# A change to a kernel

A Trainium2 kernel in raw Bass. Each change is traced through the code before it is run; then its result is given, and at the end why.

## The inputs

From the reference program:

~~~python
D_MODEL = 1024
BATCH = 1
SEQ = 256
DEPTH = 2
HEAD_DIM = 64
HG_HEADS = 4
HG_WIDTH = HG_HEADS * HEAD_DIM
HG_CHUNK = 64
ATT_HEADS = 8
ATT_KV_HEADS = 2
ATT_WIDTH = ATT_HEADS * HEAD_DIM
ATT_KV_WIDTH = ATT_KV_HEADS * HEAD_DIM
WINDOW = 128
ROPE_THETA = 10000.0
SG_GROUPS = 4
SG_WIDTH = SG_GROUPS * HEAD_DIM
SG_CHUNK = 128
MIX_WIDTH = HG_WIDTH + ATT_WIDTH + SG_WIDTH
IN_SPLITS = (HG_WIDTH, HG_WIDTH, HG_WIDTH, HG_WIDTH,
             ATT_WIDTH, ATT_KV_WIDTH, ATT_KV_WIDTH,
             SG_WIDTH, SG_WIDTH)
IN_WIDTH = sum(IN_SPLITS)
D_FF = 2816
PLE_DIM = 256
N_NORMS = 8
EPS = 1e-6
MASK_VALUE = -1e30
LB_FLOOR = 1e-30
N_META = 16
N_A_LAYERS = DEPTH // 2
N_B_LAYERS = DEPTH - N_A_LAYERS
CONV_W = 3
N_HEADS = 8
QK_NOPE_DIM = 128
QK_ROPE_DIM = 64
V_DIM = 128
Q_RANK = 384
KV_RANK = 256
Q_BLOCK = 128
N_GROUPS = 8
EXPERTS_PER_GROUP = 8
N_EXPERTS = N_GROUPS * EXPERTS_PER_GROUP
TOP_K_IN_GROUP = 2
D_EXPERT = 256
EXPERT_BLOCK = 128
NORM_EPS = 1e-6
def setup_inputs(seed=0):
    out = dict(first_inputs(seed))
    for name, value in second_inputs(seed + 1).items():
        if name != "x":
            out[name + "_2"] = value
    return out
def setup_inputs(seed=0):
    import zlib
    import numpy as np
    out = dict(_drawn_inputs(seed))
    spreads = {}
    factors = {'attn_sinks': 4.041,
     'norm_mix_g_2': 3.59,
     'norm_ffn_g_2': 3.805,
     'kv_norm_g_2': 8.0,
     'ckv_norm_g_2': 8.0,
     'cq_norm_g_2': 8.0,
     'final_norm_g_2': 2.827}
    for name, (base, spread) in spreads.items():
        noise = np.random.default_rng([zlib.crc32(name.encode()), seed]).standard_normal(out[name].shape)
        drawn = base * np.exp(spread * noise) if base else spread * noise
        out[name] = __import__('jax').numpy.asarray(drawn.astype(out[name].dtype))
    for name, factor in factors.items():
        out[name] = (out[name] * factor).astype(out[name].dtype)
    return out
~~~

## The kernel

This version passes the check below. Parts that the changes do not touch are left out, as marked.

~~~python
from contextlib import ExitStack
import numpy as np
import concourse.bass as bass
from concourse import mybir
F32 = mybir.dt.float32
I32 = mybir.dt.int32
ALU = mybir.AluOpType
ACT = mybir.ActivationFunctionType
AX = mybir.AxisListType
P = 128
D = 1024
KD = D // P
# ... lines 13 to 118 left out
class Semaphores:
    def __init__(self, sem):
# ... lines 121 to 136 left out
        self.h_upd = sem("h_upd")
# ... lines 138 to 193 left out
        self.const2_loaded = sem("const2_loaded")
# ... lines 195 to 210 left out
class MoeSemaphores:
    def __init__(self, sem):
# ... lines 213 to 219 left out
        self.xgT_ready = sem("xgT_ready")
# ... lines 221 to 229 left out
        self.added = sem("added")
def build(nc, A, out):
    ctx = ExitStack()
    with ctx:
        def sb(name, shape, dt=F32):
            return ctx.enter_context(nc.sbuf_tensor(name, shape, dt))
        S = Semaphores(lambda name: ctx.enter_context(nc.semaphore(name)))
# ... lines 237 to 249 left out
        PS = ctx.enter_context(nc.psum_tensor("PS", [P, 8, 512], F32))
        rowsf = rows[:, :, :].rearrange("p a b -> p (a b)")
        const2 = rowsf[:, 0:NCONST2]
        xT2 = rowsf[:, 1024:1024 + KD * T2].rearrange("p (k t) -> p k t", k=KD)
        def cst(name):
            o, n = CONST_AT[name]
            return const2[:, o:o + n] if name in SECOND else const[:, o:o + n]
        ident = cst("ident")
        row_at, n_rows2 = row_starts({k: A[k].shape for k in ROWS2})
# ... lines 259 to 328 left out
        def first_tables(pool):
            g_, settle = nc.gpsimd, pool.drain
            pool.wait_ge(S.small_loaded, SMALL_LOADS)
            pool.wait_ge(S.const2_loaded, 16)
# ... lines 333 to 345 left out
            for k, dst, quarter in ((k1, rope_sin, 0.0), (k2, rope_cos, np.pi / 2)):
# ... lines 347 to 354 left out
                if k is k1:
# ... lines 356 to 378 left out
        def tile2(v):
            return v.rearrange("p (a b) -> p a b", a=2)
# ... lines 381 to 383 left out
        x_in = A["x"].rearrange("o (t p) d -> p (o t) d", p=P)
# ... lines 385 to 396 left out
        M = [MoeSemaphores(lambda name: ctx.enter_context(nc.semaphore(f"moe{i}_{name}"))) for i in range(DEPTH)]
# ... lines 398 to 465 left out
        def mla_weights(sp, groups):
# ... lines 467 to 472 left out
            load(0, ring[:, 0, 0:3072], A["mla_dkv"], 2)
            load(1, ring[:, 1, 0:3072], A["mla_dq"], 2)
            load(2, ring[:, 2, 0:4096], A["mla_ukv"], 2)
            sp.wait_ge(M[0].dn_used, groups * 2 * GROUP)
            load(3, ring[:, 3, 0:4608], A["mla_uq"], 3)
            sp.wait_ge(S.mla_down_done, 6)
            wo = A["w_o_2"][0].rearrange("(k p) f -> p k f", p=P)
# ... lines 480 to 497 left out
        def mla_pe(pe):
# ... lines 499 to 507 left out
            def down(w, src, m, bank):
                for k in range(KD):
                    last = mm(PS[:, bank, 0:T2], lhsT=w[:, k, m * P:(m + 1) * P], rhs=src[:, k, :], start=k == 0, stop=k == KD - 1)
# ... lines 511 to 570 left out
            def scores(s):
# ... lines 572 to 581 left out
                if p is None:
# ... lines 583 to 595 left out
            def probs_turn(s):
                (t, p), b = STEPS[s], bank_set(s)
                pe.wait_ge(S.xn_ready, PROBS0 + s + 1)
                if p is None:
# ... lines 600 to 608 left out
            def outputs(s):
                (t, p), b = STEPS[s], bank_set(s)
                pe.wait_ge(S.mla_probsT, s + 1)
                if p is None:
# ... lines 613 to 677 left out
        KV_ITEMS = NH2 + 6
# ... lines 679 to 681 left out
        def mla_act(act):
            a_ = nc.scalar
            act.dma_start(rope_rows_, A["mla_rope"].rearrange("p (a b) -> p a b", a=2)).then_inc(S.const2_loaded, 16)
# ... lines 685 to 690 left out
            for m in range(5):
                bank = m if m < 2 else 2 + m
                act.wait_ge(S.mla_down_done, m + 1 if m < 2 else m + 2)
                a_.activation(latsq[:, m, :], PS[:, bank, 0:T2], ACT.Square).then_inc(S.mla_lat_copied, 1)
                if m == 1:
                    router_loads(act, 1)
            item = 0
            def copy(dst, w, cols_):
                nonlocal item
                bank = item % 4 if item < KV_ITEMS else 4 + (item - KV_ITEMS) % 2
                act.wait_ge(S.mla_products, item + 1)
                a_.activation(dst, PS[0:w, bank, 0:cols_], ACT.Copy).then_inc(S.mla_copied, 1)
# ... lines 703 to 712 left out
            def exps(s):
                (t, p), b = STEPS[s], 2 * (s % 4)
                act.wait_ge(S.mla_masked, s + 1)
                if p is None:
# ... lines 717 to 723 left out
            def probs_copied(s):
                (t, p), b = STEPS[s], bank_set(s)
                act.wait_ge(S.mla_probs_turned, s + 1)
                if p is None:
# ... lines 728 to 732 left out
            def outputs_copied(s):
                (t, p), b = STEPS[s], bank_set(s)
                act.wait_ge(S.mla_pv, s + 1)
                if p is None:
# ... lines 737 to 758 left out
            act.dma_start(rows[:, 3, :], A["final_norm_g_2"].unsqueeze(0).to_broadcast([P, D])).then_inc(S.final_loaded, 16)
        def mla_vec(dve):
# ... lines 761 to 785 left out
            dve.wait_ge(S.const2_loaded, 48)
            dve.wait_ge(S.mla_down_done, 3)
            def turned_by(tmp, bank):
                v_.tensor_tensor(tmp[:, 0, :], PS[:, bank, 0:T2], rope_rows_[:, 0, :], ALU.mult)
                for j in range(4):
                    a, b = 32 * j, 32 * (j ^ 1)
                    v_.tensor_tensor(tmp[a:a + 32, 1, :], PS[b:b + 32, bank, 0:T2], rope_rows_[a:a + 32, 1, :], ALU.mult)
# ... lines 793 to 818 left out
            def masked(s):
                (t, p), b, c = STEPS[s], bank_set(s), 2 * (s % 4)
                dve.wait_ge(S.mla_scores, s + 1)
                if p is None:
# ... lines 823 to 841 left out
            def scaled(s):
                (t, p), c = STEPS[s], 2 * (s % 4)
                dve.wait_ge(S.mla_probs, s + 1)
                if p is None:
# ... lines 846 to 875 left out
        def second_weights(sp, load):
            bcu = A["conv_w_in_2"][0].rearrange("(k p) f -> p k f", p=P)
# ... lines 878 to 880 left out
            w = A["conv_w_out_2"][0].rearrange("(k p) f -> p k f", p=P)
            sp.wait_ge(S.h_upd, 9)
# ... lines 883 to 890 left out
        def experts(sp, i):
            def part(e, j, n):
                src = A["expert_parts"][i][e]
# ... lines 894 to 927 left out
        def h2_copied(b, turned_at, t, n, bank, gain):
            act = nc.scalar
            act.wait_ge(S.h2_turned, H2_TURNED[b] + turned_at)
            for k in range(4):
                last = act.activation(xT[:, 4 * n + k, xcol(t)], PS[:, bank, k * P:(k + 1) * P], ACT.Copy,
                                      scale=gain[:, 4 * n + k:4 * n + k + 1])
            last.then_inc(S.h2T_act, 1)
        def h2_square(b, half_at, t, n):
            act = nc.scalar
            if half_at is not None:
# ... lines 938 to 940 left out
        def meta_copied(dve, b, turned_at, bank, outs):
            dve.wait_ge(S.h2_turned, H2_TURNED[b] + turned_at)
            for dst, gain in outs:
                last = nc.vector.tensor_tensor(dst[:, :, 0:META], PS[:, bank, 0:KD * META].rearrange("p (k w) -> p k w", w=META),
# ... lines 945 to 954 left out
        def h2_turn(b, t, n, bank, half_at):
# ... lines 956 to 958 left out
            if t == 2:
                for k in range(KD):
                    last = pe.transpose(PS[:, bank, k * META:(k + 1) * META], h[0:META, 2, k * P:(k + 1) * P], ident[0:META, 0:META])
            else:
                for k in range(4):
                    last = pe.transpose(PS[:, bank, k * P:(k + 1) * P], h[:, t, (4 * n + k) * P:(4 * n + k + 1) * P], ident)
            last.then_inc(S.h2_turned, 1)
        def meta_strips(src, w):
            for n in range(2):
                for c in range(2):
                    for j in range(4):
                        last = nc.tensor.matmul(PS[32 * j:32 * j + 32, 4 + n, :], lhsT=src[:, 2 * j + c, 0:32], rhs=w(n, 2 * j + c),
                                                start=c == 0, stop=c == 1)
                        if n == c == 1:
                            last.then_inc(S.strips_done, 1)
        def meta_fold(i, bank):
            pe = nc.tensor
            pe.wait_ge(S.const2_loaded, 32)
            pe.wait_ge(S.strips_copied, i + 1)
            for n in range(2):
                last = pe.matmul(PS[0:META, bank + n, :], lhsT=cst("fold"), rhs=strips[:, n, :], start=True, stop=True)
            last.then_inc(S.out_done, 1)
        def conv_projection(pe):
            mm = nc.tensor.matmul
            def products(t, n, ks):
                for k in ks:
                    last = mm(PS[:, 2 * t + n, :], lhsT=convT[:, k, xcol(t)], rhs=conv_out(n, k), start=k == 0, stop=k == KD - 1)
                return last
            for n in range(2):
                products(0, n, range(KD - 1))
            pe.wait_ge(S.conv_ready, KD)
            for n in range(2):
                products(0, n, [KD - 1]).then_inc(S.out_done, 1)
            meta_strips(convT, conv_out)
            products(1, 0, range(KD)).then_inc(S.out_done, 1)
            meta_fold(0, 6)
            for n in range(2):
                h2_turn(1, 0, n, n, n + 1)
            products(1, 1, range(4))
            h2_turn(1, 2, 0, 6, 4)
            h2_turn(1, 1, 0, 2, 3)
            products(1, 1, range(4, KD)).then_inc(S.out_done, 1)
        def router_products(pe, i):
            b = 2 * i + 1
            def logits(t, ks=range(KD)):
                r = META if t == 2 else P
                for k in ks:
                    last = nc.tensor.matmul(PS[0:r, 4, t * (NG + NE):(t + 1) * (NG + NE)], lhsT=xT[:, k, xcol(t)], rhs=wr[:, k, :],
                                            start=k == 0, stop=k == KD - 1)
                return last
            pe.wait_ge(M[i].router_loaded, 48)
            pe.wait_ge(S.h2T_act, H2T_ACT[b] + 2)
            logits(0)
            pe.wait_ge(S.h2T_vec, H2T_VEC[b] + 1)
            logits(2)
            pe.wait_ge(S.h2T_act, H2T_ACT[b] + 3)
            h2_turn(b, 1, 1, 3, 5)
            logits(1, range(4))
            pe.wait_ge(S.h2T_vec, H2T_VEC[b] + 2)
            logits(1, range(4, KD)).then_inc(M[i].pe_step, 1)
        def out_act(act, i, gain):
            b = 2 * i + 1
            act.wait_ge(S.strips_done, 4 * i + 4)
            nc.scalar.activation(strips, PS[:, 4:6, :], ACT.Copy).then_inc(S.strips_copied, 1)
            for n in range(2):
                h2_square(b, n + 1, 0, n)
            for n in range(2):
                h2_copied(b, n + 1, 0, n, 2 * i + n, gain)
            h2_square(b, 3, 1, 0)
            h2_square(b, 4, 2, 0)
            h2_copied(b, 4, 1, 0, 2 - 2 * i, gain)
            h2_square(b, 5, 1, 1).then_inc(S.h2_sq, 1)
        OUT_BANK = [{(0, 0): 0, (0, 1): 1, (1, 0): 2, (1, 1): 3}, {(0, 0): 6, (0, 1): 7, (1, 0): 6, (1, 1): 7}]
        FOLD_BANK = [6, 0]
        def out_added(dve, i, count, t, n):
            dve.wait_ge(S.out_done, 5 * i + count)
            c = slice(512 * n, 512 * n + 512)
            nc.vector.tensor_tensor(h[:, t, c], h[:, t, c], PS[:, OUT_BANK[i][t, n], :], ALU.add).then_inc(S.h2_half, 1)
        def out_vec(dve, i, gain):
            if i == 0:
                out_added(dve, i, 1, 0, 0)
                out_added(dve, i, 2, 0, 1)
            out_added(dve, i, 3, 1, 0)
            dve.wait_ge(S.out_done, 5 * i + 4)
            f = FOLD_BANK[i]
            nc.vector.tensor_tensor(tile2(h[0:META, 2, :]), tile2(h[0:META, 2, :]), PS[0:META, f:f + 2, :], ALU.add).then_inc(S.h2_half, 1)
            meta_copied(dve, 2 * i + 1, 3, 6, [(xT, gain)])
            out_added(dve, i, 5, 1, 1)
# ... lines 1047 to 1055 stand in the diff
            for t in range(2):
                act.wait_ge(S.h_half, 16 * DEPTH + 2 * t + 2)
# ... lines 1058 to 1063 stand in the diff
            for t in range(2):
                act.wait_ge(S.h2_half, H2_HALF[4] + t + 1)
                a_.activation(xn[:, t, :], h[:, t, :], ACT.Square, scale=1.0 / 32, accum_out=ssq[:, 0, t:t + 1]).then_inc(S.h2_sq, 1)
        def router_loads(act, i):
            with nc.allow_non_contiguous_dma(reason="short rows"):
                act.dma_start(wr[:, :, 0:NG], A["w_grp_2"][i].rearrange("(k p) f -> p k f", p=P)).then_inc(M[i].router_loaded, 16)
                act.dma_start(gk, A["norm_ffn_g_2"][i].rearrange("(p k) -> p k", k=KD)).then_inc(M[i].router_loaded, 16)
            act.dma_start(wr[:, :, NG:], A["w_exp_2"][i].rearrange("(k p) f -> p k f", p=P)).then_inc(M[i].router_loaded, 16)
        def moe_act(act, i, r):
            a_ = nc.scalar
            out_act(act, i, cols("norm_ffn_g_2", 8, 8 * i))
            act.wait_ge(S.rstd_ready, r + 1)
            act.drain()
            for t in range(3):
                w = META if t == 2 else P
                last = a_.activation(xn[0:w, t, :].rearrange("p (k c) -> p k c", k=KD),
                                     h[0:w, t, :].rearrange("p (c k) -> p k c", k=KD), ACT.Copy, scale=rs[0:w, t:t + 1])
            last.then_inc(S.xn2_ready, 1)
            act.wait_ge(M[i].vec_step, 1)
            a_.activation(r8[2], r8[1], ACT.Exp).then_inc(M[i].act_step, 1)
            act.wait_ge(M[i].vec_step, 2)
            a_.activation(r1[4], r1[3], ACT.Exp).then_inc(M[i].act_step, 1)
            act.wait_ge(M[i].routed, 1)
            groups = act.value_load(ng[0:1, 0:1], min_val=NE // GROUP, max_val=MAX_GROUPS)
            act.sem_inc(M[i].y_copied, 2)
            act.preload_act_table_set("silu_and_others")
            with act.Fori(0, groups) as g:
                act.wait_ge(gu_used[i][1], g * GROUP + GROUP)
                act.wait_ge(M[i].hidden, g + 1)
                a_.activation(sl, PS[:, 2, 0:DE], ACT.Silu).then_inc(M[i].silu, 1)
                act.wait_ge(M[i].hid_turned, g + 1)
                a_.activation(weightsT, PS[:, 4, 0:T2], ACT.Copy)
                a_.activation(hidT, PS[:, 3, 0:2 * P].rearrange("p (f c) -> p f c", f=2), ACT.Copy).then_inc(M[i].hidT_ready, 1)
                for n in range(2):
                    act.wait_ge(M[i].dn_used, g * 2 * GROUP + GROUP * (n + 1))
                    a_.activation(ysb[:, 512 * n:512 * n + 512], PS[:, 4 + n, :], ACT.Copy).then_inc(M[i].y_copied, 1)
        def second_vec(dve, rstd):
            v_, settle = nc.vector, dve.drain
            v_.memset(zp[:, :, 0:2], 0.0)
            gain = cols("norm_mix_g_2", 8)
            meta_copied(dve, 0, 3, 4, [(xT, gain)])
            last_quarter(dve, 0, 5, gain)
            h2_rstd(dve, 0, 28)
            for t in range(3):
                w = META if t == 2 else P
                last = v_.tensor_scalar(diag3[0:w, t, 0:w], ident[0:w, 0:w], rs[0:w, t:t + 1], None, ALU.mult)
            last.then_inc(S.diag_ready, 1)
            dve.wait_ge(S.r_done, 3 * DEPTH + 1)
            v_.tensor_copy(rb3, PS[:, 7, 0:T2])
            settle()
            v_.tensor_tensor(rb3sq, rb3, rb3, ALU.mult)
            settle()
            for x in range(KD):
                b = x % 2
                dve.wait_ge(S.conv_products, x + 1)
                v_.tensor_tensor(cb[:, b, 1, :], PS[:, 3 * b + 1, 0:T2], rb3sq, ALU.mult)
                v_.tensor_tensor(cb[:, b, 0, :], PS[:, 3 * b, 0:T2], rb3, ALU.mult)
                settle()
                v_.tensor_tensor(zp[:, b, 2:], cb[:, b, 1, :], PS[:, 3 * b + 2, 0:T2], ALU.mult)
                settle()
                w = [cols("conv_w_2", 1, 8 * k + x) for k in range(3)]
                v_.tensor_scalar(cy[:, b, :], zp[:, b, 0:T2], w[0], None, ALU.mult)
                settle()
                for k in (1, 2):
                    v_.scalar_tensor_tensor(cy[:, b, :], zp[:, b, k:k + T2], w[k], cy[:, b, :], ALU.mult, ALU.add)
                    settle()
                v_.tensor_tensor(convT[:, x, :], cy[:, b, :], cb[:, b, 0, :], ALU.mult).then_inc(S.conv_ready, 1)
            moe_vec(dve, 0, 29)
            mla_vec(dve)
            moe_vec(dve, 1, 33)
            for t in range(2):
                dve.wait_ge(S.h2_sq, 5 + t)
                v_.tensor_scalar(ms[:, t:t + 1], ssq[:, 0, t:t + 1], EPS, None, ALU.add).then_inc(S.ms_ready, 1)
            dve.wait_ge(S.final_loaded, 128)
            for t in range(2):
                dve.wait_ge(S.rstd_ready, 35 + t)
                v_.scalar_tensor_tensor(xn[:, t, :], h[:, t, :], rs[:, t:t + 1], rows[:, 3, :], ALU.mult, ALU.mult).then_inc(S.out_ready, 1)
        def moe_vec(dve, i, r):
            v_, settle = nc.vector, dve.drain
            dve.wait_ge(S.const2_loaded, 32)
# ... lines 1144 to 1171 left out
                w = META if t == 2 else P
                v_.tensor_scalar(lg2[0:w, t, :], PS[0:w, 4, t * (NG + NE):(t + 1) * (NG + NE)], rs[0:w, t:t + 1], None, ALU.mult)
            settle()
            gl8 = lg2[:, :, 0:NG]
            v_.tensor_reduce(r1[0], gl8, AX.X, ALU.max)
            settle()
            v_.tensor_tensor(r8[1], gl8, b8(r1[0]), ALU.subtract).then_inc(M[i].vec_step, 1)
            first_of(r8[3], gl8, r1[0], r8[0], r1[1])
            settle()
            tmp = e1.rearrange("p t (e g) -> p t e g", e=8)
            v_.tensor_tensor(tmp, lg2[:, :, NG:].rearrange("p t (g e) -> p t e g", g=NG),
                             r8[3].unsqueeze(2).to_broadcast([P, 3, 8, 8]), ALU.mult)
            settle()
            v_.tensor_reduce(r8[4], tmp, AX.X, ALU.add)
            settle()
            v_.tensor_reduce(r1[1], r8[4], AX.X, ALU.max)
            settle()
            first_of(r8[5], r8[4], r1[1], r8[0], r1[2])
            settle()
            v_.scalar_tensor_tensor(r8[6], r8[5], -1e30, r8[4], ALU.mult, ALU.add)
            settle()
            v_.tensor_reduce(r1[2], r8[6], AX.X, ALU.max)
            settle()
            v_.tensor_tensor(r1[3], r1[2], r1[1], ALU.subtract).then_inc(M[i].vec_step, 1)
            first_of(r8[7], r8[6], r1[2], r8[0], r1[5])
            v_.tensor_tensor(r8[8], r8[3], b8(cst("valid")), ALU.mult)
            settle()
            for dst, one in ((e1, r8[5]), (e2, r8[7])):
                v_.tensor_tensor(dst.rearrange("p t (g e) -> p t g e", g=NG), r8[8].unsqueeze(3).to_broadcast([P, 3, 8, 8]),
                                 one.unsqueeze(2).to_broadcast([P, 3, 8, 8]), ALU.mult)
            settle()
            v_.tensor_tensor(msel, e1, e2, ALU.add)
            settle()
            v_.tensor_tensor(sums[:, 3, :], msel[:, 0, :], msel[:, 1, :], ALU.add)
            settle()
            v_.tensor_tensor(sums[:, 4, :], sums[:, 3, :], msel[:, 2, :], ALU.add).then_inc(M[i].vec_step, 1)
            v_.tensor_tensor(tab, e12, first_slot.unsqueeze(1).unsqueeze(1).to_broadcast([P, 2, 3, NE]), ALU.mult)
            settle()
            v_.tensor_reduce(slot6, tab, AX.X, ALU.add)
            settle()
            rank = PS[:, 6, 0:192].rearrange("p (t e) -> p t e", t=3).unsqueeze(1).to_broadcast([P, 2, 3, NE])
            dve.wait_ge(M[i].pe_step, 2)
            v_.tensor_tensor(tab, e12, rank, ALU.mult)
            settle()
            v_.tensor_reduce(rank6, tab, AX.X, ALU.add)
            settle()
            v_.tensor_scalar(over6, rank6, float(BLK), float(BLK * MAX_BLOCKS), ALU.is_ge, ALU.mult)
            v_.tensor_tensor(pos.rearrange("p (a t) -> p a t", a=2), rank6, slot6, ALU.add)
            settle()
            v_.tensor_tensor(pos.rearrange("p (a t) -> p a t", a=2), pos.rearrange("p (a t) -> p a t", a=2), over6, ALU.add)
            settle()
            first_selection()
            cnt = PS[:, 6, 192:256]
            v_.tensor_tensor(thr, cnt.unsqueeze(2).to_broadcast([P, NE, 8]),
                             cst("block_starts").unsqueeze(1).to_broadcast([P, NE, 8]), ALU.is_gt)
            settle()
            v_.tensor_reduce(nextra, thr, AX.X, ALU.add)
            settle()
            v_.tensor_tensor_scan(xend, cst("ones")[:, 0:NE], nextra, 0.0, ALU.mult, ALU.add)
            settle()
            v_.tensor_tensor(dg, xend, ident[:, 0:NE], ALU.mult)
            v_.tensor_scalar(cmpk, iota[:, 0:8], float(GROUP), xend[:, NE - 1:NE], ALU.mult, ALU.is_lt)
            settle()
            v_.tensor_reduce(endcol, dg, AX.X, ALU.add)
            v_.tensor_reduce(ngf, cmpk, AX.X, ALU.add)
            settle()
            v_.tensor_scalar(cmpe[0:NE, :], iota[0:NE, 0:32], endcol[0:NE, :], None, ALU.is_ge).then_inc(M[i].vec_step, 1)
            v_.tensor_scalar(ngf, ngf, float(NE // GROUP), None, ALU.add)
            v_.tensor_copy(eid[:, 0:NE], iota[:, 0:NE])
            settle()
            v_.tensor_copy(ng, ngf)
            v_.tensor_scalar(ng_last, ngf, -1.0, None, ALU.add)
            v_.tensor_tensor(xstart, xend, nextra, ALU.subtract)
            def selection():
                v_.tensor_scalar(pos, pos, -float(P), None, ALU.add)
                settle()
                first_selection()
            def weights():
                for t in range(3):
                    v_.tensor_scalar(weights_[:, t, :], iota, pos[:, t:t + 1], wgt[0][:, t:t + 1], ALU.is_equal, ALU.mult)
# ... lines 1252 to 1262 stand in the diff
                    dve.wait_ge(M[i].selected, 2 * n + half + 1)
                    v_.tensor_tensor(xgT[:, ks], PS[:, half, :].rearrange("p (k w) -> p k w", w=P),
                                     gk[:, ks].unsqueeze(2).to_broadcast([P, HALF, P]), ALU.mult).then_inc(M[i].xgT_ready, 1)
            gathered(0, 0)
            dve.wait_ge(M[i].pe_step, 3)
            v_.tensor_scalar(eid[:, NE:NE + 32], PS[:, 7, 0:32], float(NE - 1), None, ALU.min).then_inc(M[i].routed, 1)
            dve.wait_ge(M[i].act_step, 2)
            v_.tensor_reduce(r1[6], r8[2], AX.X, ALU.add)
            v_.tensor_scalar(r1[7], r1[4], 1.0, None, ALU.add)
            settle()
            v_.tensor_tensor(r1[6], r1[6], r1[7], ALU.mult)
            settle()
            v_.reciprocal(wgt[0], r1[6])
            settle()
            v_.tensor_tensor(wgt[1], wgt[0], r1[4], ALU.mult)
            gathered(0, 1)
            v_.memset(ysb, 0.0)
            v_.memset(weightsT, 0.0)
            settle()
            dve.sem_inc(M[i].hidden, 1)
            dve.sem_inc(M[i].added, 1)
            v_.scalar_tensor_tensor(extra_slot, xstart, float(BLK), first_slot, ALU.mult, ALU.subtract)
            settle()
            v_.tensor_scalar(extra_slot, extra_slot, float(BLK * (NE - 1)), None, ALU.add)
            settle()
            v_.tensor_tensor(tab, e12, extra_slot.unsqueeze(1).unsqueeze(1).to_broadcast([P, 2, 3, NE]), ALU.mult)
            v_.tensor_scalar(over6, rank6, float(BLK), None, ALU.is_ge)
            settle()
            v_.tensor_reduce(extra6, tab, AX.X, ALU.add)
            v_.tensor_tensor(pos.rearrange("p (a t) -> p a t", a=2), rank6, slot6, ALU.add)
            settle()
            v_.tensor_tensor(extra6, extra6, over6, ALU.mult)
            settle()
            v_.tensor_tensor(pos.rearrange("p (a t) -> p a t", a=2), pos.rearrange("p (a t) -> p a t", a=2), extra6, ALU.add)
            settle()
            dve.wait_ge(M[i].routed, 1)
            groups = dve.value_load(ng[0:1, 0:1], min_val=NE // GROUP, max_val=MAX_GROUPS)
            final = dve.value_load(ng_last[0:1, 0:1], min_val=NE // GROUP - 1, max_val=MAX_GROUPS - 1)
            dve.wait_ge(S.xn2_ready, i + 1)
            def group(g, is_last):
                dve.wait_ge(M[i].y_copied, 2 * g + 2)
# ... lines 1304 to 1315 stand in the diff
                group(g, False)
            group(final, True)
            for t, banks in ((0, 6), (1, 0), (2, 2))[0:3 - i]:
                dve.wait_ge(M[i].combined, 3 * groups + t + 1)
                if i == 0 and t < 2:
                    for n in range(2):
                        c = slice(512 * n, 512 * n + 512)
                        v_.tensor_tensor(h[:, t, c], h[:, t, c], PS[:, banks + n, :], ALU.add).then_inc(S.h2_half, 1)
                else:
                    w = META if t == 2 else P
                    v_.tensor_tensor(tile2(h[0:w, t, :]), tile2(h[0:w, t, :]), PS[0:w, banks:banks + 2, :],
                                     ALU.add).then_inc(S.h2_half, 1)
        def second_pe(pe, loaded, dense):
            mm = nc.tensor.matmul
            for u, (t, n) in enumerate(((0, 0), (0, 1), (2, 0), (1, 0), (1, 1))):
                if t < 2:
                    pe.wait_ge(S.h_half, 16 * DEPTH + 2 * t + n + 1)
                h2_turn(0, t, n, 2 * t + n, None)
            pe.wait_ge(S.h2T_act, 3)
            pe.wait_ge(S.h2T_vec, 2)
            for x in range(KD):
                slot, j, b = x // 2, x % 2, x % 2
                w = ring[:, slot, :].rearrange("p (s k f) -> p s k f", s=3, k=KD)
                if j == 0:
                    loaded(16, slot)
                if x >= 2:
                    pe.wait_ge(S.conv_ready, x - 1)
                for s in range(3):
                    for k in range(KD):
                        last = mm(PS[:, 3 * b + s, 0:T2], lhsT=w[:, s, k, j * P:(j + 1) * P], rhs=xT[:, k, :],
                                  start=k == 0, stop=k == KD - 1)
                    if x == 0 and s == 1:
                        pe.wait_ge(S.diag_ready, 3 * DEPTH + 1)
                        for t in range(3):
                            r = META if t == 2 else P
                            spread_ = mm(PS[:, 7, xcol(t)], lhsT=cst("ones")[0:r, :], rhs=diag3[0:r, t, 0:r], start=True, stop=True)
                        spread_.then_inc(S.r_done, 1)
                last.then_inc(S.conv_products, 1)
                if j == 1:
                    pe.drain().then_inc(slot_free[0][slot], 1)
            pe.wait_ge(S.final_loaded, 112)
            pe.wait_ge(S.conv_ready, KD - 1)
            conv_projection(pe)
            router_products(pe, 0)
            moe_pe(pe, 0)
            mla_pe(pe)
            router_products(pe, 1)
            moe_pe(pe, 1)
        def dense_rows(src, w, bank, t, width, kk, at=0):
            rows_ = META if t == 2 else P
            for k in range(kk):
                last = nc.tensor.matmul(PS[0:rows_, bank, at:at + width], lhsT=src[:, k, xcol(t)], rhs=w[:, k, 0:width],
                                        start=k == 0, stop=k == kk - 1)
            return last
        def moe_pe(pe, i):
            mm = nc.tensor.matmul
            def warm(n):
                for _ in range(n):
                    mm(PS[:, 5, :], lhsT=ident, rhs=const[:, WARM:WARM + 512], start=True, stop=True)
            warm(9)
            pe.wait_ge(M[i].vec_step, 3)
            mm(PS[:, 6, 192:256], lhsT=cst("ones"), rhs=sums[:, 4, :], start=True, stop=True)
            mm(PS[:, 6, 0:64], lhsT=cst("before"), rhs=msel[:, 0, :], start=True, stop=True)
            mm(PS[:, 6, 64:192], lhsT=cst("before"), rhs=sums[:, 1:3, :], start=True, stop=False)
            last = mm(PS[:, 6, 64:192], lhsT=cst("ones"), rhs=sums[:, 0:4:3, :], start=False, stop=True)
            last.then_inc(M[i].pe_step, 1)
            warm(4)
            def select(n, half):
                if half == 0:
                    pe.wait_ge(M[i].onehot_ready, n)
                for k in range(HALF * half, HALF * half + HALF):
                    for t in range(3):
                        w = META if t == 2 else P
                        last = mm(PS[:, half, (k % HALF) * P:(k % HALF + 1) * P], lhsT=xn[0:w, t, k * P:(k + 1) * P],
                                  rhs=onehot[0:w, t, :], start=t == 0, stop=t == 2)
                last.then_inc(M[i].selected, 1)
            pe.wait_ge(S.xn2_ready, i + 1)
            select(1, 0)
            pe.wait_ge(M[i].vec_step, 4)
            mm(PS[:, 7, 0:32], lhsT=cst("ones")[0:NE, :], rhs=cmpe[0:NE, :], start=True, stop=True).then_inc(M[i].pe_step, 1)
            select(1, 1)
# ... lines 1397 to 1406 stand in the diff
                    last = mm(PS[0:w, bank + c, :], lhsT=weightsT[:, P * t:P * t + w], rhs=ysb[:, c * 512:(c + 1) * 512],
                              start=True, stop=True)
                last.then_inc(M[i].combined, 1)
            gu = [ring[:, j, 0:2 * PART].rearrange("p (k w) -> p k w", k=KD) for j in range(GROUP)]
            def hidden_turn(g):
                pe.wait_ge(M[i].hidden, g + 2)
                for f in range(2):
                    last = nc.tensor.transpose(PS[:, 3, f * P:(f + 1) * P], hid2[:, f * P:(f + 1) * P], ident)
                pe.wait_ge(M[i].weights_ready, g + 1)
                for t in range(3):
                    w = META if t == 2 else P
                    last = nc.tensor.transpose(PS[:, 4, P * t:P * t + w], weights_[0:w, t, :], ident[0:w, 0:w])
                last.then_inc(M[i].hid_turned, 1)
            def group(g, is_last):
                for half in range(2):
                    pe.wait_ge(M[i].xgT_ready, 2 * g + half + 1)
                    pe.wait_ge(gu_loaded[i][half], g * 64 + 64)
                    for k in range(HALF * half, HALF * half + HALF):
                        for j in range(GROUP):
                            last = mm(PS[BLK * j:BLK * (j + 1), 2, :], lhsT=xgT[:, k, j * BLK:(j + 1) * BLK],
                                      rhs=gu[j][:, k, :], start=k == 0, stop=k == KD - 1)
# ... lines 1428 to 1435 stand in the diff
                    combine(g, 1)
                    select(g + 2, 1)
                    combine(g, 2)
                hidden_turn(g)
                pe.wait_ge(M[i].hidT_ready, g + 1)
                pe.wait_ge(M[i].dn_loaded, g * 64 + 64)
                for n in range(2):
                    for f in range(2):
                        for j in range(GROUP):
                            w = ring[:, j, 4096:6144].rearrange("p (f n) -> p f n", f=2)
                            last = mm(PS[BLK * j:BLK * (j + 1), 4 + n, :], lhsT=hidT[:, f, j * BLK:(j + 1) * BLK],
                                      rhs=w[:, f, n * 512:(n + 1) * 512], start=f == 0, stop=f == 1)
                            if f == 1:
                                last.then_inc(M[i].dn_used, 1)
            with pe.Fori(0, final) as g:
                group(g, False)
            group(final, True)
            for t, bank in ((0, 6), (1, 0), (2, 2))[0:3 - i]:
                combine(groups, t, bank)
        @block.sync
        def _(sp):
            sp.dma_start(const[:, 0:CONST_FIRST], A["const_table"][:, 0:CONST_FIRST]).then_inc(S.const_loaded, 16)
            sp.dma_start(gT1[:, :], A["norm_gains"].rearrange("l n (k c) -> (l n k) c", c=P)).then_inc(S.const_loaded, 16)
            sp.dma_start(h[:, 0:2, :], x_in).then_inc(S.h_loaded, 16)
            def load(use, slot, parts):
                assert len(parts) == 3
                sp.wait_ge(unit_free[slot], use + 1)
                for dst, src in parts:
                    sp.dma_start(dst, src).then_inc(unit_loaded[slot], 16)
            def load_first(parts):
                for (dst, src), counted in zip(parts, (unit_loaded[0], unit_loaded[0], S.final_loaded)):
                    sp.dma_start(dst, src).then_inc(counted, 16)
            def kparts(slot, w, c0, n, splits=(0, 3, 6, 8)):
                dst = slot_w(slot, KD, n)
                src = w.rearrange("o (k p) f -> p (o k) f", p=P)
                return [(dst[:, a:b, :], src[:, a:b, c0:c0 + n]) for a, b in zip(splits, splits[1:])]
            def ff_parts(slot, gu, down, u):
                g = gu.rearrange("o (k p) f -> p (o k) f", p=P)
                v = ring[:, slot, 0:4096].rearrange("p (s k f) -> p s k f", s=2, k=KD)
                dn = ring[:, slot, 4096:6144].rearrange("p (j n) -> p j n", j=2)
                return [(v[:, 0], g[:, :, bass.ds(u * 256, 256)]),
                        (v[:, 1], g[:, :, bass.ds(u * 256 + D_FF, 256)]),
                        (dn, down[:, bass.ds(u * 256, 256), :].rearrange("o (j p) n -> p (o j) n", p=P))]
            def ffn(l, u0, gu, down):
                gu, down = A[gu][bass.ds(l, 1)], A[down][bass.ds(l, 1)]
                first = l == u0 == 0
                if first:
                    load_first(ff_parts(0, gu, down, 0))
                    for u in range(1, SLOTS):
                        load(0, u, ff_parts(u, gu, down, u))
                with sp.Fori(int(first), FF_UNITS // SLOTS) as it:
                    for j in range(SLOTS):
                        load(USES * l + it + (u0 + j) // SLOTS, (u0 + j) % SLOTS,
                             ff_parts((u0 + j) % SLOTS, gu, down, SLOTS * it + j))
                for u in range(SLOTS * (FF_UNITS // SLOTS), FF_UNITS):
                    load(USES * l + (u0 + u) // SLOTS, (u0 + u) % SLOTS,
                         ff_parts((u0 + u) % SLOTS, gu, down, u))
            for l in range(DEPTH):
                ffn(l, U_FFN1, "ffn1_gate_up", "ffn1_down")
                for i, (c0, n) in enumerate(IN_COLS):
                    u = U_IN + i
                    load(USES * l + u // SLOTS, u % SLOTS,
                         kparts(u % SLOTS, A["w_in"][bass.ds(l, 1)], c0, n))
                for i in range(2):
                    u = U_OUT + i
                    load(USES * l + u // SLOTS, u % SLOTS,
                         kparts(u % SLOTS, A["w_out_rows"][bass.ds(l, 1)], 512 * i, 512))
                ffn(l, U_FFN2, "ffn2_gate_up", "ffn2_down")
                s = U_PLE % SLOTS
                proj = A["ple_proj"][bass.ds(l, 1)].rearrange("o (k p) n -> p (o k) n", p=P)
                load(USES * l + U_PLE // SLOTS, s, [
                    (ring[:, s, 0:D], proj[:, 0, :]), (ring[:, s, D:2 * D], proj[:, 1, :]),
                    (ring[:, s, 2 * D:2 * D + 512].rearrange("p (t d) -> p t d", t=2),
                     A["p"][bass.ds(l, 1), 0].rearrange("o (t p) d -> p (o t) d", p=P))])
                for i in range(2):
                    u = U_PLE + 1 + i
                    load(USES * l + u // SLOTS, u % SLOTS,
                         kparts(u % SLOTS, A["ple_gate"][bass.ds(l, 1)], 512 * i, 512))
            second_weights(sp, load)
            for t in range(2):
# ... lines 1516 to 1519 left out
        def _(pool):
# ... lines 1521 to 1528 left out
            for l in range(DEPTH):
                pool.wait_ge(S.h_upd, 4 * l + 1)
# ... lines 1531 to 1533 left out
                for i in range(4):
                    nc_.dma_start(rows[:, i, :], A["norm_gains"][bass.ds(l, 1), 2 * i + 1, :].to_broadcast([P, D])).then_inc(S.rows_loaded, 16)
                nc_.dma_start(sgw[:, :, :], A["sg_spatial_w"][bass.ds(l, 1)].rearrange("o g t s -> t (o g) s")).then_inc(S.rows_loaded, 16)
                with nc.allow_non_contiguous_dma(reason="512 words"):
                    nc_.dma_start(sgb[:, :], A["sg_spatial_b"][bass.ds(l, 1)].rearrange("o g t -> t (o g)")).then_inc(S.rows_loaded, 16)
                nc_.dma_start(lng[:, :], A["sg_ln_gain"][bass.ds(l, 1), :].to_broadcast([P, 256])).then_inc(S.rows_loaded, 16)
                nc_.dma_start(hgn[:, :], A["hgrn_norm_gain"][bass.ds(l, 1), :].to_broadcast([P, HD])).then_inc(S.rows_loaded, 16)
                nc_.dma_start(sinks[:, :], A["attn_sinks"][bass.ds(l, 1), :].to_broadcast([P, 8])).then_inc(S.rows_loaded, 16)
# ... lines 1542 to 1557 left out
        def _(act):
# ... lines 1559 to 1705 left out
            with nc.allow_non_contiguous_dma(reason="a few hundred words, once"):
                act.dma_start(posi, A["positions"].rearrange("o (t p) -> p (o t)", p=P)).then_inc(S.small_loaded, 16)
            for name in ROWS2:
                r0, ap = row_at[name], A[name]
# ... lines 1710 to 1713 left out
            act.dma_start(h[0:META, 2, :], A["meta_tokens_2"]).then_inc(S.small_loaded, 16)
            act.preload_act_table_set("silu_and_others")
            act.wait_ge(S.gl_ready, 1)
            for l in range(DEPTH):
                h_copied(4 * l, 64 * l)
                if l == 0:
                    act.dma_start(const[:, CONST_FIRST:], A["const_table"][:, CONST_FIRST:]).then_inc(S.const2_loaded, 16)
# ... lines 1721 to 1733 left out
        def _(dve):
            v_ = nc.vector
            settle = dve.drain
            def rstd(r, n, width, sums=None, sq=None):
                dve.wait_ge(S.square_done, (r - POWS * DEPTH + 2 * DEPTH if sq is None else sq) + 1)
                if sums is not None:
# ... lines 1740 to 1743 left out
            def post(l, i, n0, factor, src, made=None):
# ... lines 1745 to 1749 left out
                def gained(u):
                    if made is None:
# ... lines 1752 to 1772 left out
                if made is None:
# ... lines 1774 to 1779 left out
                dve.drain().then_inc(S.h_upd, 1)
# ... lines 1781 to 1788 left out
            def spread(n, bank):
# ... lines 1790 to 1793 left out
                v_.tensor_copy(rb[:, :], PS[:, bank, 0:2 * P])
# ... lines 1795 to 1990 left out
            dve.drain().then_inc(S.h_upd, 1)
# ... lines 1992 to 2022 left out
        def _(pe):
# ... lines 2024 to 2035 left out
            def spread(n, bank):
                pe.wait_ge(S.diag_ready, n + 1)
                for t in range(2):
                    last = mm(PS[:, bank, t * P:(t + 1) * P], lhsT=cst("ones"), rhs=diag[:, t, :], start=True, stop=True)
# ... lines 2040 to 2096 left out
            def dense(slot, w, bank, t, width, src=xT, kk=KD, at=0):
                for k in range(kk):
                    last = mm(PS[:, bank, at:at + width], lhsT=src[:, k, xcol(t)], rhs=w[:, k, 0:width],
                              start=k == 0, stop=k == kk - 1)
                return last
            def mixer(l):
# ... lines 2103 to 2122 left out
                def columns(u, t, bank, ks, wait=0):
# ... lines 2124 to 2126 left out
                    for k in ks:
                        last = mm(PS[:, bank, :], lhsT=xT[:, k, xcol(t)], rhs=wu[:, k, :], start=k == 0, stop=k == KD - 1)
# ... lines 2129 to 2335 left out
def kernel(**inputs):
# ... lines 2337 to 2343 left out
    arrays["const_table2"] = CONSTS2
# ... lines 2345 to 2353 left out
~~~

## The check

Each version is built for the chip and then run in the instruction-level simulator with its race detector on. The run must end, and the outputs must be finite and agree with the reference within bounds. A version can fail by a data race, a semaphore race, a deadlock, NaN or inf, wrong values, a read of memory that it has not written, or a refusal by the build. The simulator fills memory that was never written with NaN and refuses most reads of bytes that still belong to an earlier tile.

## Change 1, to the kernel above

~~~diff
--- before.py
+++ after.py
@@ -1047,9 +1047,6 @@
             last_quarter(dve, 2 * i + 1, 5, gain)
         def second_act(act):
             a_ = nc.scalar
-            act.wait_ge(S.h_upd, 9)
-            act.dma_start(const2, A["const_table2"]).then_inc(S.const2_loaded, 16)
-            router_loads(act, 0)
             gain = cols("norm_mix_g_2", 8)
             for u, (t, n) in ((1, (0, 0)), (2, (0, 1)), (4, (1, 0))):
                 h2_copied(0, u, t, n, 2 * t + n, gain)
@@ -1058,6 +1055,9 @@
                 for n in range(2):
                     h2_square(0, None, t, n)
             h2_square(0, None, 2, 0).then_inc(S.h2_sq, 1)
+            act.wait_ge(S.h_upd, 9)
+            act.dma_start(const2, A["const_table2"]).then_inc(S.const2_loaded, 16)
+            router_loads(act, 0)
             moe_act(act, 0, 29)
             mla_act(act)
             moe_act(act, 1, 33)
@@ -1252,11 +1252,12 @@
                     v_.tensor_scalar(weights1[:, t, :], iota, pos[:, 3 + t:4 + t], wgt[1][:, t:t + 1], ALU.is_equal, ALU.mult)
                 settle()
                 v_.tensor_tensor(weights_, weights_, weights1, ALU.add).then_inc(M[i].weights_ready, 1)
-            def add_outputs(g):
-                for t in range(3):
+            def add_outputs(g, tiles=(0, 1, 2), banks=(6, 6, 6)):
+                for t in tiles:
                     w = META if t == 2 else P
                     dve.wait_ge(M[i].combined, 3 * g + t + 1)
-                    v_.tensor_tensor(tile2(h[0:w, t, :]), tile2(h[0:w, t, :]), PS[0:w, 6:8, :], ALU.add).then_inc(M[i].added, 1)
+                    v_.tensor_tensor(tile2(h[0:w, t, :]), tile2(h[0:w, t, :]), PS[0:w, banks[t]:banks[t] + 2, :],
+                                     ALU.add).then_inc(M[i].added, 1)
             def gathered(n, only=None):
                 for half in range(2) if only is None else (only,):
                     ks = slice(HALF * half, HALF * half + HALF)
@@ -1304,12 +1305,14 @@
                 weights()
                 settle()
                 if is_last:
-                    add_outputs(g)
+                    add_outputs(g, (0, 1), (6, 0))
                 else:
                     selection()
                 dve.wait_ge(M[i].silu, g + 1)
                 v_.tensor_tensor(hid2, sl, PS[:, 2, DE:2 * DE], ALU.mult).then_inc(M[i].hidden, 1)
-                if not is_last:
+                if is_last:
+                    add_outputs(g, (2,))
+                else:
                     add_outputs(g)
                     gathered(g + 1)
             with dve.Fori(0, final) as g:
@@ -1397,10 +1400,10 @@
             pe.wait_ge(M[i].routed, 1)
             groups = pe.value_load(ng[0:1, 0:1], min_val=NE // GROUP, max_val=MAX_GROUPS)
             final = pe.value_load(ng_last[0:1, 0:1], min_val=NE // GROUP - 1, max_val=MAX_GROUPS - 1)
-            def combine(n, t, bank=6):
+            def combine(n, t, bank=6, adds=None):
                 w = META if t == 2 else P
                 if bank == 6:
-                    pe.wait_ge(M[i].added, 3 * n + t + 1)
+                    pe.wait_ge(M[i].added, 3 * n + (t if adds is None else adds) + 1)
                 for c in range(2):
                     if t == 0:
                         pe.wait_ge(M[i].y_copied, 2 * n + c + 1)
@@ -1428,8 +1431,10 @@
                             if k % HALF == HALF - 1:
                                 last.then_inc(gu_used[i][half], 1)
                     if is_last and half == 0:
-                        for t in range(3):
-                            combine(g, t)
+                        combine(g, 0)
+                        combine(g, 1, 0)
+                if is_last:
+                    combine(g, 2, 6, 1)
                 if not is_last:
                     combine(g, 0)
                     select(g + 2, 0)
~~~

### Trace

1. The diff, hunk by hunk.
- Hunk 1: `act.wait_ge(S.h_upd, 9)`, the `const2` DMA (`const2_loaded`) and `router_loads(act, 0)` (`wr`, `gk`, `router_loaded`) move from before the `h2_copied` calls to after the last `h2_square`.
- Hunk 2: `add_outputs` gains `tiles` and `banks`; it reads PSUM banks `banks[t]` and `banks[t]+1`, adds into `h`, and increments `added`.
- Hunk 3: in the last group the Vector queue adds tiles 0 and 1 from banks 6-7 and 0-1 before `hidden`, then tile 2 from 6-7 after it.
- Hunk 4: `combine` gains `adds`, which replaces `t` in the wait on `added`.
- Hunk 5: in the last group, after half 0, the PE runs `combine(g, 0)` into 6-7 and `combine(g, 1, 0)` into 0-1. After half 1 it runs `combine(g, 2, 6, 1)` into 6-7.

2. Does a reader of `const2` lose its load? `meta_fold` has `pe.wait_ge(S.const2_loaded, 32)`, and `moe_vec` opens with the same count. The count of 32 is the later half of the const table plus the moved DMA. The rope DMA that gives 48 is issued in `mla_act`, after `moe_act` for i=0. That call needs `vec_step`, which the Vector queue gives only behind its own wait for 32. The moved DMA keeps its guard `h_upd` 9, so the `rows` bytes are protected as before. `router_products` waits `router_loaded` 48. All of these still hold.

3. Can the move deadlock? The ScalarE work now ahead of the DMA waits for `h2_turned` and for `h_half` 34 and 36. `second_pe` turns `h` behind `h_half` alone, and none of these needs `const2`. No cycle appears.

4. Does `h2_copied`, now ahead of `h_upd` 9, touch live bytes? It reads bank `2*t+n` after `h2_turned`. PE work completes in program order, so earlier `xT` matmuls are finished by then. The PE write of the same bank already stood without `h_upd`. `h2_square` follows `h_half` 2t+2 beyond 32. Its output line and the body of `post` are left out, so a scratch overlap there cannot be settled. This remains a small open risk.

5. Counts of the last group. Let G be the group count and F = G-1, with F at least `NE // GROUP - 1`. `NE` is 64, and four slots in `GROUP` give F >= 15, so an ordinary group always precedes the last. `dve.sem_inc(M[i].added, 1)` plus three per group makes `added` 3F+1 on entry, with `combined` at 3F.
- `combine(F, 0)` waits `added` 3F+1, met; `combined` becomes 3F+1.
- `combine(F, 1, 0)` has bank 0, so `if bank == 6` skips the `added` wait; `combined` becomes 3F+2.
- The Vector queue adds t=0 (waits 3F+1, `added` 3F+2) and t=1 (waits 3F+2, `added` 3F+3).
- `combine(F, 2, 6, 1)` waits `added` 3F+2, exactly the read of 6-7 for tile 0. `combined` becomes 3F+3.
- The t=2 add waits 3F+3 and gives `added` 3F+4. `combine(G, 0, 6)` waits 3G+1 = 3F+4.
The indices also fit: `(6, 0)[1]` is 0 and the default `(6, 6, 6)[2]` is 6. For an ordinary middle group g=7, `added` goes 22 to 25 as before. The counts agree and no wait is circular: `hidden` for F follows the two adds, whose combines precede half 1 on PE, and `silu` for F needs only half 1's `gu_used`.

6. Who else uses banks 0 and 1 when `combine(F, 1, 0)` writes them? `select(n, half)` writes bank `half`. `gathered(n)` reads it: `PS[:, half, :]` into `xgT[:, ks]`, then increments `xgT_ready`. For the last group the selection is made by `select(F+1, 0)` and `select(F+1, 1)` in group F-1. It is read by `gathered(F)`, the final statement of the Vector queue's group F-1. Half 0 brings `xgT_ready` to 2F+1 and half 1 brings it to 2F+2. Is the half 1 read finished before the PE overwrites bank 1?

7. The PE in group F runs `pe.wait_ge(M[i].xgT_ready, 2 * g + half + 1)` with half=0, value 2F+1. This proves only that bank 0 was read. It then runs the half 0 matmuls, `combine(F, 0)`, and `combine(F, 1, 0)`. With c=0 the last one writes bank 0; with c=1 it writes `PS[0:w, bank + c, :]`, bank 1, all 512 columns and 128 partitions. The wait for 2F+2 stands at the head of half=1, after this write.

8. Could another wait cover the half 1 read? With F=15:
- `xgT_ready` 31 is the half 0 read; the half 1 read gives 32.
- `added` 46 in `combine(15, 0)` is the t=2 add of group 14, which stands before `gathered(15)` on the Vector queue.
- `y_copied` 31 and 32 are ScalarE copies in group 14, resting on `dn_used` from the PE. Behind them stand `hid_turned` and `hidden` 16, which the Vector queue raised before `add_outputs(14)`.
- `gu_loaded` belongs to the weight DMAs, which wait on no Vector step after the half 0 read in any printed line.
None follows the half 1 read of `gathered(15)`. The PE and Vector queues are independent, so the instruction reading bank 1 is unordered with the matmul writing it. The delay of the half 0 matmuls is time only, not a semaphore.

9. What does that mean on the chip? The PSUM page of the Trainium skill says that a TensorE write and a VectorE read of one bank and quadrant at once raise a collision, and asks for a semaphore guard per bank. If the write came first, `xgT` half 1 would also take combined outputs in place of selected activations. Either way this is an unguarded write after read.

10. Remaining places. The add of tile 1 reads banks 0-1 after `combined` 3F+2, so that pair is ordered. The later `combine(G, 1, 0)` follows `combine(G, 0, 6)`, whose wait for `added` 3F+4 covers the tile 1 read. `combine(F, 2, 6, 1)` reads `weightsT` and `ysb` before `hidden_turn(F)` lets ScalarE replace them; `hid_turned` and `dn_used` order that. The VectorE adds have one PSUM input and fp32 operands, which is legal. ScalarE touches neither bank 0 nor 1 in the printed loop.

11. Weighing. The counts close, and the moved loads close apart from the unseen scratch. The finding is bank 1 in the last group: `combine(g, 1, 0)` stands behind `xgT_ready` 2F+1, while the read that matters signals 2F+2. The missing edge exists on every schedule and for both layers, so the race detector is expected to report it. Wrong values would need the PE to outrun the read, which its matmuls make unlikely. The forecast is a data race.

Verdict before the run: it fails with a data race (chance of passing: 10 in 100).

### Result

The version failed with a data race.

~~~text
PsumBankConflict: PSUM bank conflict (core 0): PE WRITE(PS) and the earlier DVE READ(PS) both use PSUM bank 1, partitions 0-31, and nothing orders them: the earlier instruction is DVE instruction #1052 and engine PE is only synchronized with DVE instructions through #1051.
Prior Instruction I-3287 : DVE TensorTensor wait:S[moe0_selected]>=R[DVE_tmp_3284] out=[dt.float32@arena_set+4912:[[12288, 128], [1, 512]]] in=[dt.float32@PS_set+512:[[4096, 128], [1, 512]], dt.float32@arena_set+12284:[[12288, 128], [1, 4], [0, 128]]] op=AluOpType.mult  update:S[moe0_xgT_ready]++1
Current Instruction I-6724 :  PE Matmult out=[dt.float32@PS_set+512:[[4096, 128], [1, 512]]] in=[dt.float32@arena_set+7216:[[12288, 128], [1, 512]], dt.float32@arena_set+7856:[[12288, 128], [1, 128]]] start_tensor_calc=True stop_tensor_calc=True tile_size=(128, 128) tile_position=(0, 0)  update:S[moe0_combined]++1
~~~

## Trying a fix

Steps 6 to 8 found this fault. DVE #1052 (I-3287) is the half 1 read of `PS` bank 1 in `gathered`; I-6724 is the `c == 1` matmul of `combine(g, 1, 0)`. PE, synchronized only through #1051, needs `xgT_ready` 2g+2 before that write.

~~~diff
--- before.py
+++ after.py
@@ -1433,4 +1433,5 @@
                     if is_last and half == 0:
                         combine(g, 0)
+                        pe.wait_ge(M[i].xgT_ready, 2 * g + 2)
                         combine(g, 1, 0)
                 if is_last:
~~~

The wait counts the half 1 read's own increment, so the bank 1 write follows it in both layers. It cannot deadlock: that read needs only `selected` 2g+2, which PE raised one group earlier. The later wait for the same count stays and is then already met. The `added` and `combined` counts are unchanged. The remaining risk is a later fault hidden behind this stop, perhaps in left-out lines; the printed bank handovers after it are ordered. Chance of passing: 90 in 100.

The patched version passed the check.

The run confirms that waiting for `xgT_ready` 2g+2 clears the conflict; the patched version was not run on a chip. The patch cures the fault and keeps every hunk. It orders slightly more than the fault needs: the `c` = 0 product into bank 0 also waits, though the wait could stand before `c` = 1. "needs only `selected` 2g+2" is too narrow: the read also follows `add_outputs(g - 1)`, whose `combined` PE raised one group earlier.

## Why change 1 failed

The deciding rule is the bank guard of the Trainium skill's PSUM page: a TensorE write and a VectorE read in one bank and quadrant at once raise an error and mostly give wrong data. The chip is exposed whenever the two overlap or the write comes first; neither timing was run on a chip. Before the change the last group's combines wrote only banks 6 and 7, and the half 1 wait came before any later write of bank 1.

The trace in hindsight. The forecast was right, by the real cause, and steps 6 to 8 decided it. Recounted, their values hold, as do 3F+1 through 3F+4 in step 5 and `h_half` 34 and 36 in step 3. One clause of step 5 is too strong: `silu` for F needs not only half 1's `gu_used` but also `act.wait_ge(M[i].hidden, g + 1)`, that is `hidden` F+1. Group F-1 of the Vector queue has already raised that value, so the step's conclusion that no wait is circular stands.

Step 4 left the scratch output of `h2_square` open, and step 8 leaned on unprinted DMA waits behind `gu_loaded`. The message settles the second: nothing orders the pair. The patched version keeps the moved loads and passes, so the check finds no fault in step 4's doubt.

To carry over. When a matmul result is moved into PSUM banks that another producer and reader use half by half, check for every bank written that the write is ordered, by its own wait or through others, after every earlier read of that bank; the first half's count does not cover the second half's read.
